# A change to a kernel

A Trainium2 kernel in raw Bass. Each change is traced through the code before it is run; then its result is given, and at the end why.

## The inputs

From the reference program:

~~~python
D_MODEL = 1024
BATCH = 1
SEQ = 256
DEPTH = 2
GRID_W = 64
CTX_LEN = 256
N_HEADS = 8
N_KV_HEADS = 2
HEAD_DIM = 64
GROUP = N_HEADS // N_KV_HEADS
WINDOW = 128
BLOCK = 128
ROPE_BASE = 10000.0
ROPE_FREQS = HEAD_DIM // 4
CONF_W = 256
CONF_K = 31
SC_W = 256
SC_K = 3
FN_W = 256
FN_GROUPS = 4
FN_GROUP_W = FN_W // FN_GROUPS
N_BRANCH = 4
Q_W = N_HEADS * HEAD_DIM
KV_W = N_KV_HEADS * HEAD_DIM
IN_SIZES = (Q_W, KV_W, KV_W, 2 * CONF_W, SC_W, SC_W, SC_W, FN_W, N_BRANCH * D_MODEL)
IN_W = Q_W + 2 * KV_W + 2 * CONF_W + 3 * SC_W + FN_W + N_BRANCH * D_MODEL
D_FF = 2816
FFN_K = 3
EPS = 1e-6
NEG_INF = -1e30
kernel_name = "hybrid_parallel_mixer_dit_block"
_drawn_inputs = setup_inputs
def setup_inputs(seed: int = 0) -> dict:
    key = jax.random.key(seed)
    ks = jax.random.split(key, 25)
    D = D_MODEL
    def nrm(k, shape, s):
        return jax.random.normal(k, shape, jnp.float32) * s
    return {
        "x": nrm(ks[0], (BATCH, SEQ, D), 1.0),
        "c": nrm(ks[1], (BATCH, D), 1.0),
        "ctx": nrm(ks[2], (BATCH, CTX_LEN, D), 1.0),
        "c_ctx": nrm(ks[3], (D,), 1.0),
        "w_ada": nrm(ks[4], (DEPTH, D, 6 * D), 0.5 * D ** -0.5),
        "b_ada": nrm(ks[5], (DEPTH, 6 * D), 0.02),
        "g_mix": 1.0 + nrm(ks[6], (DEPTH, D), 0.02),
        "w_in": nrm(ks[7], (DEPTH, D, IN_W), D ** -0.5),
        "attn_sink": nrm(ks[8], (DEPTH, N_HEADS), 1.0),
        "conf_dw_w": nrm(ks[9], (DEPTH, CONF_K, CONF_W), CONF_K ** -0.5),
        "conf_dw_b": nrm(ks[10], (DEPTH, CONF_W), 0.02),
        "conf_ln_g": 1.0 + nrm(ks[11], (DEPTH, CONF_W), 0.02),
        "conf_ln_b": nrm(ks[12], (DEPTH, CONF_W), 0.02),
        "sc_w": nrm(ks[13], (DEPTH, SC_K, SC_W), SC_K ** -0.5),
        "w_br_attn": nrm(ks[14], (DEPTH, Q_W, D), Q_W ** -0.5),
        "w_br_conf": nrm(ks[15], (DEPTH, CONF_W, D), CONF_W ** -0.5),
        "w_br_sconv": nrm(ks[16], (DEPTH, SC_W, D), SC_W ** -0.5),
        "w_br_fourier": nrm(ks[17], (DEPTH, FN_W, D), FN_W ** -0.5),
        "w_out": nrm(ks[18], (DEPTH, D, D), D ** -0.5),
        "g_ffn": 1.0 + nrm(ks[19], (DEPTH, D), 0.02),
        "w_up": nrm(ks[20], (DEPTH, D, 2 * D_FF), D ** -0.5),
        "ffn_dw_w": nrm(ks[21], (DEPTH, FFN_K, D_FF), FFN_K ** -0.5),
        "ffn_dw_b": nrm(ks[22], (DEPTH, D_FF), 0.02),
        "w_down": nrm(ks[23], (DEPTH, D_FF, D), D_FF ** -0.5),
        "g_final": 1.0 + nrm(ks[24], (D,), 0.02),
    }
def setup_inputs(seed=0):
    import zlib
    import numpy as np
    out = dict(_drawn_inputs(seed))
    spreads = {}
    factors = {'ctx': 3.307,
     'g_mix': 4.827,
     'attn_sink': 8.0,
     'conf_dw_b': 64.0,
     'conf_ln_g': 200.0,
     'conf_ln_b': 200.0,
     'g_ffn': 20.199,
     'ffn_dw_b': 29.533,
     'g_final': 23.077}
    for name, (base, spread) in spreads.items():
        noise = np.random.default_rng([zlib.crc32(name.encode()), seed]).standard_normal(out[name].shape)
        drawn = base * np.exp(spread * noise) if base else spread * noise
        out[name] = __import__('jax').numpy.asarray(drawn.astype(out[name].dtype))
    for name, factor in factors.items():
        out[name] = (out[name] * factor).astype(out[name].dtype)
    return out
~~~

## The kernel

This version passes the check below. Parts that the changes do not touch are left out, as marked.

~~~python
from contextlib import ExitStack
import concourse.bass as bass
from concourse import mybir
F32 = mybir.dt.float32
F32R = mybir.dt.float32r
BF16 = mybir.dt.bfloat16
ALU = mybir.AluOpType
ACT = mybir.ActivationFunctionType
AX = mybir.AxisListType
P = 128
D = 1024
DEPTH = 2
SEQ = 256
CTX = 256
KD = D // P
N_HEADS = 8
HEAD = 64
Q_W, KV_W = 512, 128
CONF_W, CONF_K = 256, 31
SC_W, SC_K = 256, 3
FN_W = 256
D_FF = 2816
HALF_FF = D_FF // 2 // P
EPS = 1e-6
NT = SEQ + CTX
PAD = (CONF_K - 1) // 2
SLOTS = 4
AHEAD = 3
# ... lines 29 to 32 left out
ADA_L = ADA_A + ADA_B
PHASES = [("in", 18, 8), ("fn", 8, 10), ("sc", 8, 10), ("at", 12, 8), ("cf", 8, 10), ("out", 8, 8),
          ("up0", 22, 8), ("dn0", 8, HALF_FF), ("up1", 22, 8), ("dn1", 8, HALF_FF)]
START, SIZE, LEN = {}, [], {}
for _name, _count, _tiles in PHASES:
    START[_name] = len(SIZE)
# ... lines 39 to 45 stand in the diff
ORDER = sorted(ADA_START, key=ADA_START.get)
FIRST_SLOTS = 6
FIRST_LEAD = AHEAD + 1
# ... lines 49 to 52 left out
POS = {_g: _p for _p, _g in enumerate(ORDER)}
# ... lines 54 to 59 left out
FILLS = []
# ... lines 61 to 64 left out
PLACE = {_f: _p for _p, _f in enumerate(FILLS)}
# ... lines 66 to 74 left out
for _name, _n in [("cc", 2 * KD), ("b_ada", DEPTH * ADA_L), ("g_mix", DEPTH * KD), ("eps", 1), ("one", 1),
                  ("g_ffn", DEPTH * KD), ("g_final", KD), ("sink", DEPTH * N_HEADS), ("conf_w", DEPTH * TAPS), ("conf_b", DEPTH * 2),
                  ("ln_g", DEPTH * 2), ("ln_b", DEPTH * 2), ("sc_w", DEPTH * 2 * SC_K),
                  ("ffn_w", DEPTH * 2 * HALF_FF * 3), ("ffn_b", DEPTH * 2 * HALF_FF)]:
# ... lines 79 to 83 left out
for _name, _n in [("ident", 128), ("mean", 128), ("fold", 32), ("chan", 132), ("pos", 768),
                  ("cos", 256), ("sin", 256)]:
# ... lines 86 to 89 left out
SUMMED = {1: 0, 2: 7, 3: 14, 4: 20}
MEAN_IN, SPREAD_IN = 5, 10
def normed(r, s):
    return (2 * r if r < 4 else 7) + s + 1
class Step:
    def __init__(self, n, idx, i=None):
        self.n, self.idx, self.i = n, idx, i
        self.slot = n % SLOTS
    def up(self, base, per=4):
        return base if self.i is None else base + per * self.i
    def filled(self, item, ahead=0):
        p = PLACE[(item, self.n + ahead)]
# ... lines 102 to 108 stand in the diff
    if groups - skip < 2:
        skip = groups = 0
    for idx in range(lead, min(skip * SLOTS, count)):
        step(Step(first + idx, idx))
    if groups:
        with eng.Fori(skip, groups) as i:
            for j in range(SLOTS):
                step(Step(first + j, j, i))
        lead = 0
    for idx in range(max(lead, groups * SLOTS), count):
        step(Step(first + idx, idx))
def program(nc, io):
    ctx = ExitStack()
    with ctx:
        base = -(-nc.sbuf_base // 32) * 32
        top = [base]
        def at(name, shape, dt, offset):
            return nc.alloc_sbuf_tensor_at(name, [P] + shape, dt, offset=offset)
        def place(name, shape, dt=F32):
            size = 4
            for s in shape:
                size *= s
            offset = top[0]
            top[0] += -(-size // 32) * 32
            return at(name, shape, dt, offset)
        SLOT = HALF_FF * P
        raw = place("raw", [SLOTS, SLOT])
        w_hi = place("w_hi", [SLOTS, SLOT], F32R)
        w_lo = place("w_lo", [SLOTS, SLOT], F32R)
        sum_off = top[0]
        ada_sum = place("ada_sum", [2, KD * P])
        X = place("X", [KD, NT])
        h_off = top[0]
# ... lines 142 to 159 left out
        sqb = place("sqb", [NT])
        sqa_off = top[0]
        sqa = place("sqa", [NT])
# ... lines 163 to 166 left out
        mod = place("mod", [2, ADA_L, 2])
# ... lines 168 to 172 left out
        root_col = place("root_col", [NT // P])
        spare = place("spare", [1])
# ... lines 175 to 181 stand in the diff
        hid_hi = at("hid_hi", [HALF_FF, NT], F32R, y_off)
        hid_lo = at("hid_lo", [HALF_FF, NT], F32R, y_off + 4 * HALF_FF * NT)
# ... lines 184 to 193 left out
        swap = [sig[j // 2][:, SEQ * (j % 2):SEQ * (j % 2 + 1)] for j in range(4)] + [sqa[:, 0:SEQ]]
        qsig = [q[:, b, :] for b in range(2)]
# ... lines 196 to 202 stand in the diff
        def reduce_bank(n):
            if n < START["fn"]:
                return psB[0]
            return psB[n % 2 + (2 if START["cf"] <= n < START["out"] else 0)]
# ... lines 207 to 213 stand in the diff
            return psB[1] if layer and n % 2 else psB[3]
        def turn_bank(layer, half):
# ... lines 216 to 220 left out
        def sem(name):
            return ctx.enter_context(nc.semaphore(name))
        raw_full = [sem(f"raw_full{s}") for s in range(SLOTS)]
        first_in = [sem(f"first_in{c}") for c in range(KD)]
# ... lines 225 to 230 left out
        mats_in, vecs_in, x_again, stored = map(sem, ("mats_in", "vecs_in", "x_again", "stored"))
        band_in, band_done, gated = map(sem, ("band_in", "band_done", "gated"))
        head_done, rest_done = sem("head_done"), sem("rest_done")
        chunk_done = sem("chunk_done")
        evac = sem("evac")
        ada_acc, reduced = sem("ada_acc"), sem("ada_reduced")
        folded, v_mm, v_done, spread, sq_last, half_done, x_half = map(sem, (
            "folded", "v_mm", "v_done", "spread", "sq_last", "half_done", "x_half"))
        tap_pool = sem("tap_pool")
        csil_done, nsink_done, mod_done, gsc_done = map(sem, ("csil_done", "nsink_done", "mod_done", "gsc_done"))
        sq_done, sq_sum, stat, root, inv, ht, h_head, h_rest = map(sem, (
            "sq_done", "sq_sum", "stat", "root", "inv", "ht", "h_head", "h_rest"))
        f_folded = sem("f_folded")
        swapped = [sem(f"swapped{j}") for j in range(5)]
        pads, rope, fc_mm, fc, fn_mm, fn_head, fn_rest = map(sem, (
            "pads", "rope", "fc_mm", "fc", "fn_mm", "fn_head", "fn_rest"))
        sc_step, sc_head, sc_rest, sigd = map(sem, ("sc_step", "sc_head", "sc_rest", "sigd"))
        s_mm, negm, expd, den, pn, t_mm, pt, o_mm, o_head, o_rest = map(sem, (
            "s_mm", "negm", "expd", "den", "pn", "t_mm", "pt", "o_mm", "o_head", "o_rest"))
        k_head, k_rest, q_head, q_rest = map(sem, ("k_head", "k_rest", "q_head", "q_rest"))
        tap, ln_mean, ln_xc, ln_sq, ln_var, ln_root, ln_inv, ln_n, ln_silu, ln_head, ln_rest = map(sem, (
            "tap", "ln_mean", "ln_xc", "ln_sq", "ln_var", "ln_root", "ln_inv", "ln_n", "ln_silu", "ln_head",
# ... lines 253 to 259 stand in the diff
            return vec[:, VEC[name] + i:VEC[name] + i + 1]
        def Vd(name, i):
# ... lines 262 to 288 left out
        NB = [len(batches(0)), len(batches(1))]
# ... lines 290 to 305 left out
        def _(sp):
# ... lines 307 to 336 left out
            def swap_pairs(layer, j):
                sp.wait_ge(evac, layer * PER_LAYER + (j if j < 4 else 12) + 1)
                src = q[:, j, 0:SEQ] if j < 4 else k_all[:, 0:SEQ]
                for h in range(2):
                    sp.dma_start(swap[j][h:P:2, :], src[1 - h:P:2, :]).then_inc(swapped[j], 16)
            for layer in range(DEPTH):
                for name, _, tiles in PHASES:
                    src = io[f"w_{name}{layer}"]
                    def load(st):
                        if st.n < FIRST_LEAD:
                            return
                        if st.i is None and st.n - layer * PER_LAYER in SWAP_AT[layer]:
                            swap_pairs(layer, SWAP_AT[layer][st.n - layer * PER_LAYER])
                        p = PLACE[("w", st.n)]
# ... lines 351 to 357 stand in the diff
                                load_ada(ADA_AT[st.n - AHEAD])
                        else:
# ... lines 360 to 365 stand in the diff
                        sp.wait_ge(tap_pool, POOL_STEPS)
# ... lines 367 to 377 stand in the diff
            pool.memset(csil_wide[:, :, :], 0.0).then_inc(wide_zero, 1)
            pool.memset(glu[:, :, :, :], 0.0).then_inc(pads, 1)
            pool.wait_ge(first_head, 1)
            pool.tensor_tensor(w_lo[:, 0, FIRST_TILES * P:KD * P], raw[:, 0, FIRST_TILES * P:KD * P],
                               w_hi[:, 0, FIRST_TILES * P:KD * P].bitcast(F32), ALU.subtract).then_inc(first_low, 1)
            pool.wait_ge(first_mm, KD)
            pool.memset(cx[:, :, :, :], 0.0).then_inc(pads, 1)
            for layer in range(DEPTH):
                if layer:
                    pool.wait_ge(chunk_done, PER_LAYER)
                    pool.memset(cx[:, :, :, :], 0.0).then_inc(pads, 1)
                    pool.memset(glu[:, :, :, :], 0.0).then_inc(pads, 1)
                S = streams(layer)
                T = SEQ * S
                n0 = layer * PER_LAYER
# ... lines 393 to 415 left out
                for j in range(CONF_K):
# ... lines 417 to 423 left out
                    pool.tensor_scalar(part, src, w, 0.0, ALU.mult, ALU.add).then_inc(tap_pool, 1)
                    pool.wait_ge(tap_pool, c0 + 2 * j + 1)
                    pool.tensor_tensor(dst, dst, part, ALU.add).then_inc(tap_pool, 1)
                def add(n, idx, o, src):
                    pool.wait_ge(evac, n + idx + 1)
                    dst = branch_sum(layer, o)
                    pool.tensor_tensor(dst, dst, src[:, 0:T], ALU.add).then_inc(m_sum, 1)
                for idx in range(LEN["sc"]):
                    add(n0 + START["sc"], idx, idx, gtmp[idx % 2])
                for group in range(4):
                    for half in range(2):
# ... lines 435 to 443 stand in the diff
                            dst = hid_lo[:, bass.ds(st.up(pair, 2), 1), 0:T].rearrange("p a t -> p (a t)")
# ... lines 445 to 455 stand in the diff
                w0 = w_hi[:, st.slot, tile * P:(tile + 1) * P]
                w1 = w_lo[:, st.slot, tile * P:(tile + 1) * P]
# ... lines 458 to 465 left out
            def idle(count):
                for _ in range(count):
                    pe.matmul(psA[3][:, 0:256], glu[:, 0, 0, 0:P], glu[:, 1, 0, 0:256], start=True, stop=True)
# ... lines 469 to 475 stand in the diff
                return mm
            def first_product(c):
# ... lines 478 to 524 left out
            def lead(layer, name, T, count, hi, lo, ready, r=None):
                first = layer * PER_LAYER + START[name]
                sts = [Step(first + j, j) for j in range(AHEAD)]
                if name in LAST_LATE:
                    lead_late(sts, count, hi[:, :, 0:T], lo[:, :, 0:T], ready)
                    return
                for st in sts:
                    begin(st)
                splits = [slice(0, T)] if r is None else [slice(SEQ * s, SEQ * (s + 1)) for s in range(T // SEQ)]
                for s, cols in enumerate(splits):
                    for kk in range(count):
                        if r is not None and s == 0 and norm_streams(r) > 1:
                            if kk == 2:
                                mean_square(r, 1)
                            if kk == 5:
                                spread_inverse(r, 1)
                        if r is not None and s == 0:
                            pe.wait_ge(h_head, ready[1] + kk + 1)
                            for st in sts:
                                product_high(psA[st.slot][:, cols], st, kk, hi[:, kk, cols], kk == 0)
                            pe.wait_ge(ready[0], ready[1] + kk + 1)
                            for st in sts:
                                mm = product_low(psA[st.slot][:, cols], st, kk, lo[:, kk, cols], kk == count - 1)
                                if kk == count - 1 and s == len(splits) - 1:
                                    mm.then_inc(chunk_done, 1)
                            continue
                        pe.wait_ge(ready[0], ready[1] + count * s + kk + 1)
                        for st in sts:
                            mm = product(psA[st.slot][:, cols], st, kk, hi[:, kk, cols], lo[:, kk, cols],
                                         kk == 0, kk == count - 1)
                            if kk == count - 1 and s == len(splits) - 1:
                                mm.then_inc(chunk_done, 1)
            def last_pair(st, hi, lo, count, r):
# ... lines 558 to 566 left out
                for i, one in enumerate(pair):
# ... lines 568 to 574 left out
                    mm.then_inc(chunk_done, 1)
            def mean_square(r, s):
                if s:
# ... lines 578 to 583 stand in the diff
                    for b in range(2 * s, 2 * s + 2):
                        mm = pe.matmul(psB[0][:, b:b + 1], squares[:, b * P:(b + 1) * P], M("mean")[:, 0:1],
                                       start=(not last and b == 2 * s), stop=bool(last), skip_group_check=True)
                mm.then_inc(stat, 1)
            def spread_inverse(r, s):
                pe.wait_ge(inv, normed(r, s))
                for b in range(2 * s, 2 * s + 2):
# ... lines 591 to 599 stand in the diff
            for part, squares in enumerate((sqa, tmp[0], sqb)):
                pe.wait_ge(first_sum, 3 + part)
                for b in range(4):
                    mm = pe.matmul(psB[0][:, b:b + 1], squares[:, b * P:(b + 1) * P], M("mean")[:, 0:1],
                                   start=(part == 0 and b == 0), stop=(part == 2), skip_group_check=True)
            mm.then_inc(stat, 2)
            pe.wait_ge(csil_done, 1)
            first_product(0)
            pe.wait_ge(inv, 2)
# ... lines 609 to 643 left out
            for layer in range(DEPTH):
# ... lines 645 to 824 left out
                def project(st):
# ... lines 826 to 834 left out
                    mm.then_inc(chunk_done, 1)
                    reduction_read(st, 1)
                lead(layer, "out", T, KD, mg_hi, mg_lo, (m_rest, 8 * layer))
# ... lines 838 to 849 stand in the diff
                             2 * layer + 1)
                        walk(pe, layer, "up0", lift, lead=AHEAD, skip=straight)
                    else:
                        walk(pe, layer, "up1", lift, skip=straight)
                    def lower(st):
# ... lines 855 to 860 left out
                        for c in range(HALF_FF):
                            mm = product(psA[st.slot][:, 0:T], st, c, hid_hi[:, c, 0:T], hid_lo[:, c, 0:T],
# ... lines 863 to 911 stand in the diff
                if before is not None:
                    act.wait_ge(*before)
                if count % 8 >= 2:
                    act.wait_ge(sq_sum, SUMMED[count // 8] + count % 8 - 1)
                src = X[:, o, 0:T] if isinstance(o, int) else X[:, bass.ds(o, 1), 0:T].rearrange("p a t -> p (a t)")
                act.activation((sqa if direct else sqb)[:, 0:T], src, ACT.Square).then_inc(sq_done, 1)
            def last_squares(r, written):
                early_table(ACT.Sqrt)
                act.wait_ge(sq_sum, SUMMED[r] + 6)
                act.wait_ge(*written)
                act.activation(sqb[:, 0:SEQ], X[:, KD - 1, 0:SEQ], ACT.Square).then_inc(sq_last, 1)
            def stream_square(r, o, s, written):
                cols = slice(SEQ * s, SEQ * (s + 1))
# ... lines 925 to 928 left out
            def norm_root(r, s):
                act.wait_ge(stat, normed(r, s))
                act.activation(root_col[:, 2 * s:2 * s + 2], psB[0][:, 2 * s:2 * s + 2], ACT.Sqrt,
                               bias=V("eps", 0)).then_inc(root, 1)
# ... lines 933 to 994 left out
            for layer in range(DEPTH):
# ... lines 996 to 1145 left out
                def squares(name, r):
# ... lines 1147 to 1153 left out
                def all_squares(name, r):
                    sts = [Step(n0 + START[name] + idx, idx) for idx in range(LEN[name])]
                    for st in sts[:-2] if T == NT else sts:
                        squares(name, r)(st)
                    if T == NT:
                        last_pair(name, r, sts[-2], sts[-1], layer)
                all_squares("out", 2 * layer + 1)
# ... lines 1161 to 1166 stand in the diff
                        act.activation(dst, sig[b][:, 0:T], ACT.Copy).then_inc(hid_head, 1)
                    def lift(st):
                        head(st, size(st, layer, f"up{f}"))
# ... lines 1170 to 1196 stand in the diff
                if st.i is None and st.n + AHEAD >= TOTAL:
                    return
                s = (st.n + AHEAD) % SLOTS
                r, _ = st.filled("w", AHEAD)
                dve.wait_ge(head_done, st.up(st.n + AHEAD + 1))
# ... lines 1202 to 1208 stand in the diff
                if kk == 0 and POS[g] == 0:
                    dve.wait_ge(first_turn, KD)
                elif kk == 0:
                    dve.wait_ge(folded, POS[g])
                else:
                    dve.wait_ge(ada_acc, ADA_STEPS[a] - ada_vectors(a))
                for vv in range(ada_vectors(a)):
                    w, dst, c = raw[:, p % SLOTS, 0:KD * P], ada_sum[:, vv, :], csil[:, kk, vv:vv + 1]
# ... lines 1217 to 1288 left out
            def inverse_root(r, s):
                dve.wait_ge(root, normed(r, s))
                dve.reciprocal(root_col[:, 2 * s:2 * s + 2], root_col[:, 2 * s:2 * s + 2]).then_inc(inv, 1)
# ... lines 1292 to 1361 left out
            for layer in range(DEPTH):
                n0 = layer * PER_LAYER
                S = streams(layer)
# ... lines 1365 to 1581 left out
                def residual(name, which, r, ada_col):
                    def step(st):
                        rest(st, size(st, name))
                        if r is not None and st.idx > 0:
                            add_square(8 * r + st.idx - 1, T)
                        dve.wait_ge(chunk_done, st.up(st.n + 1))
                        o = st.up(st.idx)
                        for s in range(S):
                            bank = psA[st.slot]
                            cols = slice(s * SEQ, (s + 1) * SEQ)
                            old = x_in if layer == 0 and name == "out" else X
                            if st.i is None:
                                dst, src = X[:, st.idx, cols], old[:, st.idx, cols]
                                g = mod[:, layer, ada_col + st.idx, s:s + 1]
                            else:
                                dst = X[:, bass.ds(o, 1), cols].rearrange("p a t -> p (a t)")
                                src = dst
                                g = mod[:, layer, bass.ds(o + ada_col, 1), s:s + 1].rearrange("p a b -> p (a b)")
                            op = dve.scalar_tensor_tensor(dst, bank[:, cols], g, src, ALU.mult, ALU.add)
                        op.then_inc(evac, 1)
                        if layer == 0:
                            ada_behind(st)
                    return step
                if layer == 0:
                    dve.wait_ge(x_again, 16)
                def all_residuals(name, r, ada_col):
                    sts = [Step(n0 + START[name] + idx, idx) for idx in range(LEN[name])]
# ... lines 1609 to 1611 left out
                        last_pair(name, r, sts[-2], sts[-1])
                all_residuals("out", 2 * layer + 1, 16)
                norm(layer, 1)
# ... lines 1615 to 1620 stand in the diff
                        dve.wait_ge(chunk_done, st.up(st.n + 1))
                        if st.idx % 2 == 0:
# ... lines 1623 to 1625 left out
                            dve.wait_ge(cv, st.up(c0 + 1, 4))
                            dve.scalar_tensor_tensor(t3[:, :, 1:SEQ], p3[:, :, 0:SEQ - 1], Vd("ffn_w", st.up(w, 6)),
                                                     t3[:, :, 1:SEQ], ALU.mult, ALU.add).then_inc(cv, 1)
                            dve.wait_ge(cv, st.up(c0 + 2, 4))
                            dve.scalar_tensor_tensor(t3[:, :, 0:SEQ - 1], p3[:, :, 1:SEQ],
                                                     Vd("ffn_w", st.up(w + 2, 6)), t3[:, :, 0:SEQ - 1],
                                                     ALU.mult, ALU.add).then_inc(evac, 1)
                        else:
                            dve.wait_ge(silu, st.up(p0 + pair + 1, 2))
                            if st.i is not None or pair >= 2:
                                dve.wait_ge(hid_rest, st.up(p0 + pair - 1, 2))
                            dve.tensor_tensor(sig[b][:, 0:T], ps, tmp[b][:, 0:T], ALU.mult).then_inc(evac, 1)
                        if layer == 0:
# ... lines 1639 to 1657 stand in the diff
    def put(name, a, off=0):
        m[:a.shape[0], MAT[name] + off:MAT[name] + off + a.shape[1]] = a
# ... lines 1660 to 1668 left out
    scale = 1.0 / np.sqrt(SEQ * 64)
# ... lines 1670 to 1674 left out
    inv = np.float32(10000.0) ** (-np.arange(16, dtype=np.float32) / np.float32(16))
# ... lines 1676 to 1678 left out
        for half in range(2):
            a[axis * 32 + half:axis * 32 + 32:2] = pos[axis][None, :] * inv[:, None]
    m[:, MAT["cos"]:MAT["cos"] + SEQ] = np.tile(np.cos(a), (2, 1))
    side = np.where(np.arange(P) % 2 == 0, -1.0, 1.0)[:, None].astype(np.float32)
    m[:, MAT["sin"]:MAT["sin"] + SEQ] = np.tile(np.sin(a), (2, 1)) * side
    return m
def kernel(**inputs):
# ... lines 1686 to 1690 left out
        kk, mm = w.shape
        return w.reshape(kk // P, P, mm // P, P).transpose(2, 0, 1, 3)
    def chunks(t):
        n, c = t.shape[:2]
        return np.ascontiguousarray(t.transpose(0, 2, 1, 3).reshape(n, P, c * P))
    def channels(x):
        return x.T.reshape(-1, P, x.shape[0]).transpose(1, 0, 2)
    arrays = {"mat": constants()}
# ... lines 1699 to 1707 left out
    def put(name, cols, off=0):
# ... lines 1709 to 1720 left out
    put("ffn_w", a["ffn_dw_w"].reshape(DEPTH, 3, 2 * HALF_FF, P).transpose(3, 0, 2, 1).reshape(P, -1))
    put("ffn_b", a["ffn_dw_b"].reshape(-1, P).T)
# ... lines 1723 to 1728 stand in the diff
                                             .transpose(3, 1, 0, 2, 4).reshape(KD, P, -1))
    for layer in range(DEPTH):
        w = a["w_in"][layer]
        at = np.cumsum([0, Q_W, KV_W, KV_W, 2 * CONF_W, SC_W, SC_W, SC_W, FN_W])
# ... lines 1733 to 1745 left out
        arrays[f"w_out{layer}"] = chunks(tiles(a["w_out"][layer]))
        up = tiles(a["w_up"][layer]).reshape(2, 2, HALF_FF, KD, P, P)
# ... lines 1748 to 1754 stand in the diff
    program(nc, io)
    r = run(nc, [arrays], core_ids=[0])
    return np.ascontiguousarray(r.results[0]["out"].reshape(1, SEQ, D))
~~~

## The check

Each version is built for the chip and then run in the instruction-level simulator with its race detector on. The run must end, and the outputs must be finite and agree with the reference within bounds. A version can fail by a data race, a semaphore race, a deadlock, NaN or inf, wrong values, a read of memory that it has not written, or a refusal by the build. The simulator fills memory that was never written with NaN and refuses most reads of bytes that still belong to an earlier tile. The race detector takes semaphore waits and drains, with what follows from them, as order. Queue order serves between TensorE's matmuls and transposes, except in the row-tile case below; on another engine it does not order a compute instruction's write after an earlier compute instruction's read, whatever the distance. It also counts as data races, when nothing orders them, two engines on one PSUM bank and 32-partition quadrant, reads included; two matmuls from different row tiles of one tiling mode into one bank and quadrant; and two Pool instructions in which different Q7 cores both read or both write the same 16 partitions, the cores being counted from each operand's start partition. A wait on an engine's compute instruction covers its earlier compute instructions. Most reads of SBUF or PSUM bytes last written under another tensor's name are refused, padding included.

## Change 1, to the kernel above

~~~diff
--- before.py
+++ after.py
@@ -39,7 +39,24 @@
     LEN[_name] = _count
     SIZE += [_tiles] * _count
 PER_LAYER = len(SIZE)
-TOTAL = DEPTH * PER_LAYER
+DN_LAST = HALF_FF
+START_LAST, LEN_LAST = dict(START), dict(LEN)
+for _name, _, _ in PHASES:
+    START_LAST[_name] = len(SIZE) - PER_LAYER
+    LEN_LAST[_name] = DN_LAST if _name in ("dn0", "dn1") else LEN[_name]
+    SIZE += [KD if _name in ("dn0", "dn1") else SIZE[START[_name]]] * LEN_LAST[_name]
+TOTAL = len(SIZE)
+def first_of(layer, name):
+    return PER_LAYER + START_LAST[name] if layer else START[name]
+def count_of(layer, name):
+    return LEN_LAST[name] if layer else LEN[name]
+def down_last(n):
+    for f in range(2):
+        c = n - first_of(1, f"dn{f}")
+        if 0 <= c < DN_LAST:
+            return DN_LAST * f + c
+    return None
+FINISH = 3
 ADA_START = {2: START["in"] + 1, 3: START["in"] + 9, 4: START["at"] + 5, 5: START["at"] + 13,
              8: START["up0"] + 2, 9: START["up0"] + 10, 6: START["dn0"],
              7: START["up1"], 10: START["up1"] + 8, 11: START["up1"] + 16}
@@ -102,7 +119,7 @@
         per = 0 if self.i is None else (PLACE[(item, self.n + ahead + SLOTS)] - p) * 16 // SLOTS
         return p % SLOTS, self.up(16 * (p // SLOTS + 1), per)
 def walk(eng, layer, name, step, lead=0, skip=0, keep=0):
-    first, count = layer * PER_LAYER + START[name], LEN[name]
+    first, count = first_of(layer, name), count_of(layer, name)
     if lead:
         skip = max(skip, -(-lead // SLOTS))
     groups = (count - keep) // SLOTS
@@ -175,7 +192,10 @@
         q_hi = place("q_hi", [2, P], F32R)
         q_lo = place("q_lo", [2, P], F32R)
         ada_part = place("ada_part", [2, P * KD // 32])
+        row_sum = place("row_sum", [4])
+        row_root = place("row_root", [2, 2])
         assert top[0] <= nc.sbuf_usable_end, (top[0], nc.sbuf_usable_end)
+        gate_rows, g_rows = ada_sum[:, 0, :], ada_sum[:, 1, :]
         mg_hi = at("mg_hi", [KD, NT], F32R, y_off)
         mg_lo = at("mg_lo", [KD, NT], F32R, y_off + 4 * KD * NT)
         assert y_off + 4 * NT * 2 * HALF_FF <= t_off
@@ -196,7 +216,6 @@
         gtmp = [at(f"gtmp{b}", [NT], F32, sum_off + 4 * NT * b) for b in range(2)]
         gsig = [at(f"gsig{b}", [NT], F32, sum_off + 4 * NT * (2 + b)) for b in range(2)]
         assert 4 * NT * 4 <= 4 * 2 * KD * P
-        x_g = at("x_g", [KD, SEQ], F32, h_off)
         y_out = at("y_out", [2, D], F32, h_off + 4 * KD * NT)
         psA = [ctx.enter_context(nc.psum_tensor(f"psA{b}", [P, 512], F32)) for b in range(4)]
         psB = [ctx.enter_context(nc.psum_tensor(f"psB{b}", [P, 512], F32)) for b in range(4)]
@@ -207,7 +226,6 @@
         spread_bank = [psB[3], psB[0]]
         out_bank = psB[2]
         last_bank = [psB[2], psB[1]]
-        row_bank = [psB[1], psB[2], psB[3], psA[0]]
         def gate_bank(layer, n):
             return psA[2 * layer + n % 2]
         def mix_bank(layer, n):
@@ -253,7 +271,10 @@
             "ln_rest"))
         m_sum, m_head, m_rest = map(sem, ("m_sum", "m_head", "m_rest"))
         cv, silu, hid_head, hid_rest, fin = map(sem, ("cv", "silu", "hid_head", "hid_rest", "fin"))
-        fin_act, x_scaled, x_scaled_last, rows = map(sem, ("fin_act", "x_scaled", "x_scaled_last", "rows"))
+        fin_act, g_in, gate_wide, gate_done = map(sem, ("fin_act", "g_in", "gate_wide", "gate_done"))
+        low_scaled, high_scaled, row_full, row_squared, row_scaled = map(sem, (
+            "low_scaled", "high_scaled", "row_full", "row_squared", "row_scaled"))
+        part_done, row_rooted, row_inv = map(sem, ("part_done", "row_rooted", "row_inv"))
         def M(name, n=128, off=0):
             return mat[:, MAT[name] + off:MAT[name] + off + n]
         def V(name, i):
@@ -351,7 +372,7 @@
                         if st.n == FIRST_LEAD:
                             sp.wait_ge(first_low, 1)
                         slot_free(p, 0 if st.i is None else SLOTS * st.i)
-                        dst = raw[:, p % SLOTS, 0:tiles * P]
+                        dst = raw[:, p % SLOTS, 0:(KD if layer and name in ("dn0", "dn1") else tiles) * P]
                         if st.i is None:
                             sp.dma_start(dst, src[st.idx]).then_inc(raw_full[p % SLOTS], 16)
                             if st.n - AHEAD in ADA_AT:
@@ -360,6 +381,10 @@
                             sp.dma_start(dst, src[bass.ds(st.up(st.idx), 1)].rearrange("a p n -> p (a n)"))\
                                 .then_inc(raw_full[p % SLOTS], 16)
                     walk(sp, layer, name, load, skip=LEN[name] if layer == 0 or name in ("in", "fn") else 0)
+                    if layer and name == "up0":
+                        sp.wait_ge(m_sum, 48)
+                        sp.wait_ge(evac, PER_LAYER + START["out"])
+                        sp.dma_start(g_rows, io["g_rows"]).then_inc(g_in, 16)
                     if layer == 0 and name == "cf":
                         sp.wait_ge(chunk_done, START["fn"] + 1)
                         sp.wait_ge(tap, CONF_K)
@@ -367,11 +392,11 @@
                         sp.wait_ge(o_mm, NB[0])
                         sp.wait_ge(evac, START["at"] + LEN["at"])
                         sp.dma_start(x_in[:, :, :], io["x"]).then_inc(x_again, 16)
-            for piece in range(4):
-                side, t = divmod(piece, 2)
-                sp.wait_ge((fin, fin_act)[t], side + 1)
-                sp.dma_start(io["out"][t, :, 512 * side:512 * side + 512], y_out[:, t, 512 * side:512 * side + 512])\
-                    .then_inc(stored, 16)
+            for t in range(2):
+                for side in range(2):
+                    sp.wait_ge((fin_act, fin)[side], t + 1)
+                    sp.dma_start(io["out"][t, :, 512 * side:512 * side + 512], y_out[:, t, 512 * side:512 * side + 512])\
+                        .then_inc(stored, 16)
             sp.wait_ge(stored, 16 * 4)
         @block.gpsimd
         def _(pool):
@@ -435,9 +460,19 @@
                         add(n0 + START["at"], 3 * group + 2, 2 * group + half, (gtmp if group == 0 else tmp)[half])
                 for idx in range(LEN["cf"]):
                     add(n0 + START["cf"], idx, idx, tmp[idx % 2])
+                def scale_low(n):
+                    c = down_last(n)
+                    if c is not None:
+                        p = PLACE[("w", n)]
+                        pool.wait_ge(gate_done, 2)
+                        pool.wait_ge(raw_full[p % SLOTS], 16 * (p // SLOTS + 1))
+                        pool.tensor_tensor(raw[:, p % SLOTS, 0:D // 2], raw[:, p % SLOTS, 0:D // 2],
+                                           gate_rows[:, 0:D // 2], ALU.mult).then_inc(low_scaled, 1)
                 for f in range(2):
                     p0 = HALF_FF * (2 * layer + f)
                     def hidden_rest(st):
+                        if st.i is None:
+                            scale_low(st.n + AHEAD + 1)
                         if st.idx % 2:
                             pair, b = st.idx // 2, (st.idx // 2) % 2
                             pool.wait_ge(hid_head, st.up(p0 + pair + 1, 2))
@@ -445,11 +480,10 @@
                             src = hid_hi[:, bass.ds(st.up(pair, 2), 1), 0:T].rearrange("p a t -> p (a t)")
                             pool.tensor_tensor(dst, sig[b][:, 0:T], src.bitcast(F32), ALU.subtract)\
                                 .then_inc(hid_rest, 1)
-                    walk(pool, layer, f"up{f}", hidden_rest)
-            for kk in range(KD - 1):
-                pool.wait_ge(evac, PER_LAYER + START["dn1"] + kk + 1)
-                pool.tensor_scalar(x_g[:, kk, :], X[:, kk, 0:SEQ], V("g_final", kk), 0.0, ALU.mult, ALU.add)\
-                    .then_inc(x_scaled, 1)
+                    walk(pool, layer, f"up{f}", hidden_rest, keep=AHEAD + 1)
+                    if layer:
+                        for c in range(DN_LAST):
+                            scale_low(first_of(layer, f"dn{f}") + c + AHEAD + 1)
         @block.tensor
         def _(pe):
             def product(out, st, tile, hi, lo, first, last):
@@ -469,7 +503,7 @@
             def begin(st):
                 pe.wait_ge(rest_done, st.up(st.n + 1))
                 if st.n >= SLOTS:
-                    pe.wait_ge(evac, st.up(st.n - SLOTS + 1))
+                    pe.wait_ge(evac, st.up(st.n - SLOTS + 1 - (DN_LAST if st.n >= first_of(1, "up1") else 0)))
             def from_h(st, T, out):
                 for kk in range(KD):
                     mm = product(out, st, kk, h_hi[:, kk, 0:T], h_lo[:, kk, 0:T], kk == 0, kk == KD - 1)
@@ -578,6 +612,9 @@
                     pe.wait_ge(root, normed(r, 0))
                 for last, squares in enumerate((sqa, sqb)):
                     if last:
+                        if r == 3:
+                            gate_across(0, 2)
+                    if last:
                         pe.wait_ge(sq_last, normed(r, s) - 2)
                     else:
                         pe.wait_ge(sq_sum, SUMMED[r] + 6 + s)
@@ -591,9 +628,18 @@
                     mm = pe.matmul(spread_bank[s][:, b * P:(b + 1) * P], root_col[:, b:b + 1].to_broadcast([P, P]),
                                    M("ident"), start=True, stop=True)
                 mm.then_inc(spread, 1)
+            def gate_across(o0, o1):
+                pe.wait_ge(mod_done, POS[11] + 1)
+                for o in range(o0, o1):
+                    mm = pe.matmul(psB[1 + o // 4][:, o % 4 * P:(o % 4 + 1) * P],
+                                   mod[:, 1, 40 + o, 0:1].to_broadcast([P, P]), M("ident"), start=True, stop=True)
+                if o1 == KD:
+                    mm.then_inc(gate_wide, 1)
             def norm_stat(r):
                 mean_square(r, 0)
+                gate_across(2, 4)
                 spread_inverse(r, 0)
+                gate_across(4, KD)
             pe.wait_ge(pads, 1)
             idle(11)
             pe.wait_ge(mats_in, 16)
@@ -838,12 +884,21 @@
                 walk(pe, layer, "out", project, lead=AHEAD)
                 if layer:
                     norm_stat(2 * layer + 1)
+                def rows_of_x():
+                    pe.wait_ge(gate_done, 2)
+                    for t in range(2):
+                        for o in range(KD):
+                            pe.matmul(psB[2 * t + o // 4][:, o % 4 * P:(o % 4 + 1) * P], X[:, o, t * P:(t + 1) * P],
+                                      M("ident"), start=(o % 4 == 0), stop=False, is_transpose=True,
+                                      skip_group_check=True)
                 for f in range(2):
                     def lift(st):
                         reduce_in_front(st)
                         begin(st)
                         from_h(st, T, psA[st.slot][:, 0:T]).then_inc(chunk_done, 1)
                         reduction_read(st, 1)
+                        if layer and f == 0 and st.i is None and st.idx == AHEAD:
+                            rows_of_x()
                     straight = LEN["up0"] if layer == 0 else 0
                     if f == 0:
                         lead(layer, "up0", T, KD, h_hi, h_lo, (h_rest, 16 * (2 * layer + 1)),
@@ -863,49 +918,57 @@
                                          c == 0, c == HALF_FF - 1)
                         mm.then_inc(chunk_done, 1)
                         reduction_read(st, 1)
+                    def rows_product(st, t, side, last):
+                        out, half = psB[2 * t + side][:, :], slice(512 * side, 512 * side + 512)
+                        hi, lo = (x[:, st.idx, t * P:(t + 1) * P] for x in (hid_hi, hid_lo))
+                        w0, w1 = w_hi[:, st.slot, half], w_lo[:, st.slot, half]
+                        pe.matmul(out, hi, w0, start=False, stop=False, skip_group_check=True)
+                        pe.matmul(out, lo, w0, start=False, stop=False, skip_group_check=True)
+                        return pe.matmul(out, hi, w1, start=False, stop=last, skip_group_check=True)
+                    def lower_rows(st):
+                        pe.wait_ge(rest_done, st.n + 1)
+                        pe.wait_ge(hid_rest, HALF_FF * (2 * layer + f) + st.idx + 1)
+                        for t in range(2):
+                            for side in range(2):
+                                mm = rows_product(st, t, side, False)
+                        mm.then_inc(chunk_done, 1)
+                    def finish_rows(sts):
+                        for t in range(2):
+                            for side in range(2):
+                                for st in sts:
+                                    if t == 0 and side == 0:
+                                        pe.wait_ge(rest_done, st.n + 1)
+                                        pe.wait_ge(hid_rest, HALF_FF * (2 * layer + f) + st.idx + 1)
+                                    mm = rows_product(st, t, side, st is sts[-1])
+                                mm.then_inc(row_full, 1)
                     name = f"dn{f}"
-                    lead(layer, name, T, HALF_FF, hid_hi, hid_lo, (hid_rest, HALF_FF * (2 * layer + f)))
-                    walk(pe, layer, name, lower, lead=AHEAD, skip=LEN[name] if layer == 0 else 0)
-            def final_mean(squares, last):
-                for b in range(2):
-                    mm = pe.matmul(psB[0][:, b:b + 1], squares[:, b * P:(b + 1) * P], M("mean")[:, 0:1],
-                                   start=(not last and b == 0), stop=last, skip_group_check=True)
-                if last:
-                    mm.then_inc(stat, 1)
-            def turn_rows(kk, t):
-                if kk < KD - 1:
-                    pe.wait_ge(x_scaled, kk + 1)
-                else:
-                    pe.wait_ge(x_scaled_last, 1)
-                mm = pe.transpose(row_bank[2 * (kk // 4) + t][:, (kk % 4) * P:(kk % 4 + 1) * P],
-                                  x_g[:, kk, t * P:(t + 1) * P], M("ident"))
-                if kk % 4 == 3:
-                    mm.then_inc(rows, 1)
-            pe.wait_ge(evac, PER_LAYER + START["dn1"] + 1)
-            pe.wait_ge(sq_sum, SUMMED[2 * DEPTH] + 6)
-            final_mean(sqa, False)
-            for kk in range(4):
-                turn_rows(kk, 0)
-            pe.wait_ge(sq_last, normed(2 * DEPTH, 0) - 2)
-            final_mean(sqb, True)
-            for kk in range(4):
-                turn_rows(kk, 1)
-            for t in range(2):
-                for kk in range(4, KD):
-                    turn_rows(kk, t)
+                    if layer == 0:
+                        lead(layer, name, T, HALF_FF, hid_hi, hid_lo, (hid_rest, HALF_FF * (2 * layer + f)))
+                        walk(pe, layer, name, lower, lead=AHEAD, skip=LEN[name])
+                        continue
+                    sts = [Step(first_of(layer, name) + c, c) for c in range(DN_LAST)]
+                    for st in sts[:-FINISH] if f else sts:
+                        lower_rows(st)
+                    if f:
+                        finish_rows(sts[-FINISH:])
         @block.scalar
         def _(act):
             def head(st, tiles):
                 if st.i is None and st.n + AHEAD >= TOTAL:
                     return
                 r, full = st.filled("w", AHEAD)
-                act.wait_ge(raw_full[r], full)
+                c = down_last(st.n + AHEAD) if st.i is None else None
+                if c is None:
+                    act.wait_ge(raw_full[r], full)
+                else:
+                    act.wait_ge(low_scaled, c + 1)
+                    act.wait_ge(high_scaled, c + 1)
                 if st.n >= 1:
                     act.wait_ge(chunk_done, st.up(st.n))
                 s = (st.n + AHEAD) % SLOTS
                 act.activation(w_hi[:, s, 0:tiles * P], raw[:, r, 0:tiles * P], ACT.Copy).then_inc(head_done, 1)
             def size(st, layer, name):
-                return SIZE[START[name]] if st.i is not None else SIZE[(st.n + AHEAD) % PER_LAYER]
+                return SIZE[START[name]] if st.i is not None else SIZE[min(st.n + AHEAD, TOTAL - 1)]
             def early_table(func):
                 act.activation(spare[:, 0:1], V("one", 0), func)
             def square(count, o, T, direct, before):
@@ -1161,6 +1224,7 @@
                 norm(layer, 1)
                 for f in range(2):
                     p0 = HALF_FF * (2 * layer + f)
+                    past = DN_LAST if layer and f else 0
                     def hidden_head(n, pair, b):
                         act.wait_ge(evac, n)
                         dst = hid_hi[:, bass.ds(pair, 1), 0:T].rearrange("p a t -> p (a t)")
@@ -1170,27 +1234,44 @@
                         pair, b = st.idx // 2, (st.idx // 2) % 2
                         if st.idx % 2 == 0:
                             if st.i is not None or st.idx:
-                                hidden_head(st.up(st.n), st.up(pair - 1, 2), 1 - b)
+                                hidden_head(st.up(st.n - past), st.up(pair - 1, 2), 1 - b)
                             act.wait_ge(chunk_done, st.up(st.n + 1))
-                            act.wait_ge(evac, st.up(st.n - 2))
+                            act.wait_ge(evac, st.up(st.n - 2 - past))
                             act.activation(tmp[b][:, 0:T], psA[st.slot][:, 0:T], ACT.Identity,
                                            bias=Vd("ffn_b", st.up(p0 + pair, 2)),
                                            scale=Vd("ffn_w", st.up(3 * (p0 + pair) + 1, 6))).then_inc(cv, 1)
                         else:
-                            act.wait_ge(evac, st.up(st.n))
+                            act.wait_ge(evac, st.up(st.n - past))
                             act.activation(tmp[b][:, 0:T], tmp[b][:, 0:T], ACT.Silu).then_inc(silu, 1)
+                        if layer and f == 0 and st.i is None and st.idx == 1:
+                            act.wait_ge(gate_wide, 1)
+                            for side in range(2):
+                                act.activation(gate_rows[:, 512 * side:512 * side + 512], psB[1 + side][:, :], ACT.Copy)\
+                                    .then_inc(gate_done, 1)
                     walk(act, layer, f"up{f}", lift, skip=1 if layer else LEN["up0"], keep=AHEAD)
-                    hidden_head(n0 + START[f"dn{f}"], HALF_FF - 1, (HALF_FF - 1) % 2)
-                    if f == 0:
+                    hidden_head(first_of(layer, f"dn{f}") - past, HALF_FF - 1, (HALF_FF - 1) % 2)
+                    if layer:
+                        for c in range(DN_LAST):
+                            head(Step(first_of(layer, f"dn{f}") + c, c), KD if c + AHEAD < DN_LAST else 8)
+                    elif f == 0:
                         walk(act, layer, "dn0", lambda st: head(st, size(st, layer, "dn0")), keep=AHEAD)
                     else:
                         all_squares("dn1", 2 * layer + 2)
-            norm_root(2 * DEPTH, 0)
-            act.wait_ge(inv, normed(2 * DEPTH, 0))
-            for side in range(2):
-                act.wait_ge(rows, 2 * side + 2)
-                act.activation(y_out[:, 1, 512 * side:512 * side + 512], row_bank[2 * side + 1][:, :], ACT.Copy,
-                               scale=root_col[:, 1:2]).then_inc(fin_act, 1)
+            early_table(ACT.Sqrt)
+            for t in range(2):
+                for side in range(2):
+                    piece = 2 * t + side
+                    act.wait_ge(row_full, piece + 1)
+                    act.activation((sqa, sqb)[side][:, :], psB[piece][:, :], ACT.Square,
+                                   accum_out=row_sum[:, piece:piece + 1]).then_inc(row_squared, 1)
+                act.wait_ge(row_squared, 2 * t + 2)
+                act.wait_ge(part_done, t + 1)
+                act.activation(row_root[:, t, 1:2], row_sum[:, 2 * t + 1:2 * t + 2], ACT.Sqrt, bias=row_root[:, t, 0:1],
+                               scale=1.0 / D).then_inc(row_rooted, 1)
+                act.wait_ge(row_inv, t + 1)
+                act.wait_ge(row_scaled, 2 * t + 1)
+                act.activation(y_out[:, t, 0:512], y_out[:, t, 0:512], ACT.Copy, scale=row_root[:, t, 1:2])\
+                    .then_inc(fin_act, 1)
         @block.vector
         def _(dve):
             def rest(st, tiles):
@@ -1202,7 +1283,16 @@
                 dve.tensor_tensor(w_lo[:, s, 0:tiles * P], raw[:, r, 0:tiles * P],
                                   w_hi[:, s, 0:tiles * P].bitcast(F32), ALU.subtract).then_inc(rest_done, 1)
             def size(st, name):
-                return SIZE[START[name]] if st.i is not None else SIZE[(st.n + AHEAD) % PER_LAYER]
+                return SIZE[START[name]] if st.i is not None else SIZE[min(st.n + AHEAD, TOTAL - 1)]
+            def scale_high(n):
+                c = down_last(n)
+                if c is not None:
+                    p = PLACE[("w", n)]
+                    if c == 0:
+                        dve.wait_ge(gate_done, 2)
+                    dve.wait_ge(raw_full[p % SLOTS], 16 * (p // SLOTS + 1))
+                    dve.tensor_tensor(raw[:, p % SLOTS, D // 2:D], raw[:, p % SLOTS, D // 2:D],
+                                      gate_rows[:, D // 2:D], ALU.mult).then_inc(high_scaled, 1)
             def ada_step(a):
                 p, g, kk = PLACE[("ada", a)], a // 8, a % 8
                 dve.wait_ge(raw_full[p % SLOTS], 16 * (p // SLOTS + 1))
@@ -1615,6 +1705,8 @@
                 for f in range(2):
                     p0 = HALF_FF * (2 * layer + f)
                     def lift(st):
+                        if st.i is None:
+                            scale_high(st.n + AHEAD + 1)
                         rest(st, size(st, f"up{f}"))
                         pair, b = st.idx // 2, (st.idx // 2) % 2
                         ps = psA[st.slot][:, 0:T]
@@ -1639,19 +1731,32 @@
                             ada_behind(st)
                     walk(dve, layer, f"up{f}", lift, skip=1 if layer else LEN["up0"], keep=AHEAD)
                     name = f"dn{f}"
-                    if f == 0:
-                        walk(dve, layer, name, residual(name, 1, None, 40), keep=AHEAD, skip=LEN[name] if layer == 0 else 0)
+                    if layer:
+                        for c in range(DN_LAST):
+                            n = first_of(layer, name) + c
+                            scale_high(n + AHEAD + 1)
+                            rest(Step(n, c), KD if c + AHEAD < DN_LAST else 8)
+                    elif f == 0:
+                        walk(dve, layer, name, residual(name, 1, None, 40), keep=AHEAD, skip=LEN[name])
                     else:
                         all_residuals(name, 2 * layer + 2, 40)
-            dve.wait_ge(evac, TOTAL)
-            dve.tensor_scalar(x_g[:, KD - 1, :], X[:, KD - 1, 0:SEQ], V("g_final", KD - 1), None, ALU.mult)\
-                .then_inc(x_scaled_last, 1)
-            inverse_root(2 * DEPTH, 0)
-            dve.wait_ge(inv, normed(2 * DEPTH, 0))
-            for side in range(2):
-                dve.wait_ge(rows, 2 * side + 1)
-                dve.tensor_scalar(y_out[:, 0, 512 * side:512 * side + 512], row_bank[2 * side][:, :],
-                                  root_col[:, 0:1], None, ALU.mult).then_inc(fin, 1)
+            dve.wait_ge(g_in, 16)
+            for t in range(2):
+                for side in range(2):
+                    cols = slice(512 * side, 512 * side + 512)
+                    dve.wait_ge(row_full, 2 * t + side + 1)
+                    dve.tensor_tensor(y_out[:, t, cols], psB[2 * t + side][:, :], g_rows[:, cols], ALU.mult)\
+                        .then_inc(row_scaled, 1)
+                    if side == 0:
+                        dve.wait_ge(row_squared, 2 * t + 1)
+                        dve.tensor_scalar(row_root[:, t, 0:1], row_sum[:, 2 * t:2 * t + 1], 1.0 / D, EPS,
+                                          ALU.mult, ALU.add).then_inc(part_done, 1)
+                dve.wait_ge(row_rooted, t + 1)
+                dve.reciprocal(row_root[:, t, 1:2], row_root[:, t, 1:2]).then_inc(row_inv, 1)
+                dve.wait_ge(row_inv, t + 1)
+                dve.wait_ge(row_scaled, 2 * t + 2)
+                dve.tensor_scalar(y_out[:, t, 512:D], y_out[:, t, 512:D], row_root[:, t, 1:2], None, ALU.mult)\
+                    .then_inc(fin, 1)
 def constants():
     import numpy as np
     m = np.zeros((P, NMAT), np.float64)
@@ -1723,6 +1828,7 @@
     vec[:, VEC["eps"]] = EPS
     vec[:, VEC["one"]] = 1.0
     arrays["vec"] = vec
+    arrays["g_rows"] = np.ascontiguousarray(np.broadcast_to(a["g_final"].reshape(1, D), (P, D)))
     arrays["w_ada"] = np.ascontiguousarray(a["w_ada"].reshape(DEPTH, KD, P, 6, D).transpose(0, 3, 1, 2, 4)
                                            .reshape(-1, P, D))
     arrays["w_first"] = np.ascontiguousarray(a["w_ada"][0].reshape(KD, P, 6, KD, P)[:, :, 0:2]
@@ -1748,7 +1854,11 @@
         down = tiles(a["w_down"][layer])
         for f in range(2):
             arrays[f"w_up{f}{layer}"] = chunks(up[:, f].transpose(1, 0, 2, 3, 4).reshape(2 * HALF_FF, KD, P, P))
-            arrays[f"w_dn{f}{layer}"] = chunks(down[:, f * HALF_FF:(f + 1) * HALF_FF])
+            if layer == 0:
+                arrays[f"w_dn{f}{layer}"] = chunks(down[:, f * HALF_FF:(f + 1) * HALF_FF])
+            else:
+                arrays[f"w_dn{f}{layer}"] = np.ascontiguousarray(
+                    a["w_down"][layer].reshape(2, HALF_FF, P, D)[f])
     nc = bacc.Bacc("TRN2", target_bir_lowering=False, num_devices=1)
     io = {name: nc.dram_tensor(name, x.shape, F32, kind="ExternalInput").ap() for name, x in arrays.items()}
     io["out"] = nc.dram_tensor("out", (SEQ // P, P, D), F32, kind="ExternalOutput").ap()
~~~

### Trace

1. The diff, in order.
 - Constants: the last layer gets phases `dn0`/`dn1` of `DN_LAST = 11` steps with KD = 8 tiles each. `TOTAL`, `first_of`, `count_of` and `down_last` follow.
 - `walk`: takes its bounds from the new functions.
 - SBUF: `row_sum` [4] and `row_root` [2,2] are added; `gate_rows`/`g_rows` name rows of `ada_sum`; `x_g` goes.
 - PSUM: `row_bank` goes. Semaphores: `x_scaled` and `rows` go, twelve arrive.
 - SP: shorter dn loads, a `g_rows` DMA, a new store order.
 - Pool: `scale_low`; the `x_g` loop goes.
 - PE: `begin` offset, `gate_across` into psB[1..2], `rows_of_x` into psB[0..3], `lower_rows`, `finish_rows`; the final mean and turn go.
 - ACT: `head` waits on the scaled halves, a gate copy, a new tail. DVE: `scale_high`, a new tail.
 - Host: `g_rows` and row-layout `w_dn`.

2. Layout and size of the down weights. The host gives `reshape(2, HALF_FF, P, D)[f]`, so step c is [128, 1024]. The load takes `KD*P` = 1024 columns, and raw slots hold 11*128 = 1408. `gate_rows` is 8*128 = 1024 wide. Shapes agree.

3. Gate broadcast. lhsT is `mod[:, 1, 40+o, 0:1].to_broadcast([P, P])` and the moving operand is the identity, so out[m, n] = mod[n], as wanted. Each `start=True` in a bank clears bits, not data (the Trainium skill's PSUM page), and nothing accumulates there. `gate_wide` is raised at o1 = KD; ACT copies psB[1] and psB[2] and raises `gate_done` to 2. The `r == 3` test and the `if layer` call match the second layer's FFN norm.

4. Are bytes of `ada_sum` still in use as `gtmp`/`gsig`? Row 0 is 4096 bytes, exactly gtmp's 2*512*4. SP waits `m_sum` 48 = 2 layers * (8+8+8) and evac up to `START["out"]` before it writes row 1. ACT writes row 0 after `gate_wide`, which PE raises after the out projection, whose inputs need the branch sums. Both rows are later read under the name `ada_sum`, which wrote them. No stale name here.

5. `rows_of_x`. PE waits `gate_done` 2, so ACT's reads of psB[1..2] have ended; psB[3]'s spread was read to make h, on which `lead` waits. Transposes of fp32 have start only at o%4 == 0; later ones find clear bits and overwrite, setting them, so X.T lies in the four banks: psB[2t+side]. The later products with `start=False` add onto it. Up0 and up1 outputs go to psA, so nothing printed disturbs the open groups.

6. Could `begin` for up1 reuse psA too early? The last layer's dn steps raise no evac, and the subtraction of 11 accounts for that. Let m be the first up1 step less 11, the count of evacs after up0. It waits for m-3, while its slot (m+11)%4 = (m-1)%4 was last used by up0 step m-1. That wait alone does not cover it. PE, however, has already waited `hid_rest` for all eleven pairs of up0, and the last pair's `hidden_head` waits evac for the last up0 step. The next trip uses slot m%4, last up0 step m-4, also covered.

7. Scaling and its waits. `head` waits `low_scaled` and `high_scaled` at c+1; Pool scales columns 0:512, DVE 512:1024, disjoint halves of one slot, after `raw_full`. Pool's `keep=AHEAD+1` = 4 leaves (22-4)//4 = 4 groups, idx 16..21 unrolled, so n+4 reaches c = 0 at idx 18. DVE's keep of 3 gives the same four groups and the same trip. c = 4..10 follow in the dn loops. `gate_done` comes at ACT idx 1, much earlier, so no cycle appears.

8. Final group order. `finish_rows` closes t = 0 side 0, then (0,1), (1,0), (1,1), each with `mm.then_inc(row_full, 1)`. So at `row_full` 1 psB[0] is whole; PE goes on in psB[1]. PE against the readers uses different banks.

9. Who reads psB[0] then? ACT: `act.wait_ge(row_full, piece + 1)`, then `act.activation((sqa, sqb)[side][:, :], psB[piece][:, :], ACT.Square, ...)`, with piece = 0. DVE: `dve.wait_ge(row_full, 2 * t + side + 1)`, then `dve.tensor_tensor(y_out[:, t, cols], psB[2 * t + side][:, :], g_rows[:, cols], ALU.mult)`, with 2t+side = 0. Both read all 128 partitions of the same bank once the same count 1 is met. Does any wait order them?

10. The waits between them. On DVE, `row_squared` is waited on after the multiply of side 0. On ACT, `row_scaled` is waited on after both squares. `part_done` is raised by DVE after its read of psB[0], but ACT waits on it only after squaring psB[0] and psB[1]. Earlier lines give nothing: `g_in` is an SP load. So the two reads of psB[0] have no order. The Trainium skill's PSUM page states that two engines on one bank and quadrant collide even when both only read, and the check counts it.

11. Other trips. For psB[1], DVE waits `row_squared` 1 (the square of piece 0), then `row_full` 2; ACT squares piece 1 on `row_full` 2 alone. Also unordered. For t = 1 the pair on psB[2] has the same form. The removed tail gave `row_bank[2 * side]` to DVE and `row_bank[2 * side + 1]` to ACT, so there each bank had one reader.

12. The rest of the tail. `row_root[:, t, 1:2]` goes ACT, DVE, then both, through `row_rooted` and `row_inv`. `y_out` halves are waited for by `row_scaled` 2t+1 and 2t+2; stores wait `fin_act` and `fin` at t+1. The variance is the sum of both halves /D plus EPS. These hold.

13. Weighing. No printed line suggests a build refusal, a hang, or wrong arithmetic. `slot_free` and some PE parts are left out. The certain fault is the unordered pair of reads of psB[0..3] by ACT and DVE, present on every schedule. The forecast is a reported PSUM bank conflict.

Verdict before the run: it fails with a data race (chance of passing: 4 in 100).

### Result

The version failed with a data race.

~~~text
PsumBankConflict: PSUM bank conflict (core 0): Activation READ(psB0) and the earlier DVE READ(psB0) both use PSUM bank 4, partitions 0-31, and nothing orders them: the earlier instruction is DVE instruction #1219 and engine Activation is only synchronized with DVE instructions through #1218.
Prior Instruction I-14028 : DVE TensorTensor wait:S[row_full]>=1 out=[dt.float32@y_out_103_set:[[2048, 128], [1, 512]]] in=[dt.float32@psB0_set:[[512, 128], [1, 512]], dt.float32@ada_sum_52_set+1024:[[2048, 128], [1, 512]]] op=AluOpType.mult  update:S[row_scaled]++1
Current Instruction I-11319 : ACT Activation wait:S[row_full]>=1 out=[dt.float32@sqa_68_set:[[512, 128], [1, 512]], dt.float32@row_sum_83_set:[[4, 128], [1, 1]]] in=[dt.float32@psB0_set:[[512, 128], [1, 512]], 0, 1, 0] func=ActivationFunctionType.Square  update:S[row_squared]++1
~~~

## Trying a fix

Steps 10 and 11 found this. DVE #1219 is the `y_out` multiply of `psB[0]`; Activation, synchronized only through #1218, squares that bank, both after `row_full` 1. All four pieces need one reader ordered behind the other. ACT squares first, so `row_squared` at piece + 1 suffices.

~~~diff
--- before.py
+++ after.py
@@ -1745,5 +1745,5 @@
                 for side in range(2):
                     cols = slice(512 * side, 512 * side + 512)
-                    dve.wait_ge(row_full, 2 * t + side + 1)
+                    dve.wait_ge(row_squared, 2 * t + side + 1)
                     dve.tensor_tensor(y_out[:, t, cols], psB[2 * t + side][:, :], g_rows[:, cols], ALU.mult)\
                         .then_inc(row_scaled, 1)
~~~

Square number piece + 1 waits for `row_full` at the same count, so the new wait carries the PE writes too and puts each DVE read behind ACT's. No cycle: both squares of a `t` precede ACT's waits on `part_done`, `row_inv` and `row_scaled`, and of ACT's work those need only squares and `Sqrt` activations already issued. The run had reached the tail, so earlier races are unlikely; what remains is a hidden fault after the first bank or wrong final values. Chance of passing: 89 in 100.

The patched version passed the check.

The run confirms that giving DVE's multiply the wait `row_squared` at piece + 1, in place of its `row_full` wait, removes the reported conflict, and that no later fault in the tail was hidden; the patched version was not run on a chip. The order is real for all four banks, so this is a cure. It gives up the two engines starting on one bank together, which the hazard forbids anyway. DVE may still multiply one bank while ACT squares the next.

## Why change 1 failed

The deciding rule, from the Trainium skill's PSUM page, is that two engines on one bank and quadrant conflict even when both only read. Before the change, the final tail gave each bank of `row_bank` a single reader, so no wait between ACT and DVE was needed there.

A chip would be harmed if the reads overlap: that page reports `PSUM_COLLISION`, status 1004 and mostly wrong data for ScalarE and VectorE reading one bank together. No chip run is shown.

The trace in hindsight. Steps 9 and 10 decided it, and step 11 rightly extends it to the other banks. Step 1 miscounts the semaphores: eleven arrive, not twelve, since `fin_act` was there before, and `x_scaled_last` goes along with `x_scaled` and `rows`. In the patched version the wait `dve.wait_ge(row_squared, 2 * t + 1)` before `part_done` is already met by the wait above it.

To carry over. When a change lets ACT and DVE both read one PSUM bank and quadrant after the same semaphore count, look for a wait, or a chain of waits, that places one engine's read after the other's completion; being reads does not excuse them.
